# A change to a kernel

A Trainium2 kernel in raw Bass. Each change is traced through the code before it is run; then its result is given, and at the end why.

## The inputs

From the reference program:

~~~python
D_MODEL = 1024
BATCH = 1
SEQ = 256
DEPTH = 2
GRID_W = 64
CTX_LEN = 256
N_MIXERS = 2
N_SSD_LAYERS = (DEPTH + 1) // 2
N_ATTN_LAYERS = DEPTH // 2
EPS = 1e-6
SSM_EXPAND = 2
D_INNER = SSM_EXPAND * D_MODEL
SSM_HEADDIM = 64
SSM_HEADS = D_INNER // SSM_HEADDIM
SSM_STATE = 128
SSM_GROUPS = 4
SSM_HPG = SSM_HEADS // SSM_GROUPS
SSM_CONV = 5
SSM_CHUNK = 128
GN = SSM_GROUPS * SSM_STATE
CONV_DIM = D_INNER + 2 * GN
D_IN_PROJ = 2 * D_INNER + 2 * GN + 2 * SSM_HEADS
HEAD_DIM = 64
N_Q_HEADS = D_MODEL // HEAD_DIM
N_KV_HEADS = 4
GQA_GROUP = N_Q_HEADS // N_KV_HEADS
WINDOW = 128
ATTN_BLOCK = 128
ROPE_BASE = 10000.0
ROPE_PAIRS = HEAD_DIM // 4
QKV_DIM = (N_Q_HEADS + 2 * N_KV_HEADS) * HEAD_DIM
N_EXPERTS = 16
N_EXPERT_GROUPS = 4
EXPERTS_PER_GROUP = N_EXPERTS // N_EXPERT_GROUPS
TOPK_GROUPS = 1
TOP_K = 2
D_EXPERT = 512
D_SHARED = 512
kernel_name = 'hybrid_ssd_swa_moe_dit_prefix'
~~~

The reference program's inputs, by name, type and shape:

~~~text
x: float32 [1, 256, 1024]
c: float32 [1, 1024]
ctx: float32 [1, 256, 1024]
c_ctx: float32 [1024]
ada_w: float32 [2, 1024, 6144]
ada_b: float32 [2, 6144]
norm1_w: float32 [2, 1024]
norm2_w: float32 [2, 1024]
ssd_in_w: float32 [1, 1024, 5184]
ssd_conv_w: float32 [1, 5, 3072]
ssd_conv_b: float32 [1, 3072]
ssd_dt_bias: float32 [1, 2, 32]
ssd_a_log: float32 [1, 2, 32]
ssd_d: float32 [1, 32]
ssd_norm_w: float32 [1, 2048]
ssd_out_w: float32 [1, 2048, 1024]
attn_qkv_w: float32 [1, 1024, 1536]
attn_sink: float32 [1, 16]
attn_out_w: float32 [1, 1024, 1024]
router_w: float32 [1024, 16]
router_bias: float32 [16]
moe_w_gate: float32 [2, 16, 1024, 512]
moe_w_up: float32 [2, 16, 1024, 512]
moe_w_down: float32 [2, 16, 512, 1024]
shared_w_gate: float32 [2, 1024, 512]
shared_w_up: float32 [2, 1024, 512]
shared_w_down: float32 [2, 512, 1024]
final_norm_w: float32 [1024]
~~~

## The kernel

This version passes the check below. Parts that the changes do not touch are left out, as marked.

~~~python
from contextlib import ExitStack
import numpy as np
import concourse.bass as bass
from concourse import mybir
F32 = mybir.dt.float32
BF16 = mybir.dt.bfloat16
U32 = mybir.dt.uint32
ALU = mybir.AluOpType
ACT = mybir.ActivationFunctionType
AX = mybir.AxisListType
P = 128
D = 1024
KD = D // P
S = 256
T = 2 * S
NT = T // P
# ... lines 17 to 34 left out
NE = 16
FE = 512
CAP = [128, 96]
# ... lines 38 to 146 left out
def build(nc, a, out):
# ... lines 148 to 170 left out
    with ExitStack() as ctx:
# ... lines 172 to 190 left out
        flag = sb("flag", [1, 1], mybir.dt.int32)
# ... lines 192 to 216 left out
        ps = ctx.enter_context(nc.psum_tensor("ps", [P, 8, 512], F32))
# ... lines 218 to 266 left out
        sl = [[tmp[:, c + 16 * n:c + 16 * n + 16] for n in range(4)] for c in (5568, 3472)]
# ... lines 268 to 288 left out
        TOK = [T, S]
# ... lines 290 to 312 left out
        s_gu, s_sg, s_hid, s_sd, s_hT, s_yn4, s_yu = (
            [sem(f"{n}{l}") for l in range(2)] for n in ("gate_up", "silu_gate", "hidden", "shared_down", "hiddenT",
                                                         "expert_out", "expert_out_used"))
        s_mt8, s_mtv, s_mr, s_val, s_sel, s_rk, s_oh, s_ix, s_flag, s_gi = (
# ... lines 317 to 338 left out
        NOUT = [2 * NT, NT]
# ... lines 340 to 347 left out
        def dense_free(l, e, j):
            return (s_gu[l], KF * (e + 2)) if j < 4 else (s_yn4[l], NOUT[l] * (e + 1))
# ... lines 350 to 353 left out
        def choose(eng, l):
            eng.wait_ge(s_flag, l + 1)
            return eng.value_load(flag[0:1, 0:1], min_val=0, max_val=1) == 0
# ... lines 357 to 383 left out
            eng.wait_ge(s_w[u.slot], u.arrived + n * u.step)
        block = ctx.enter_context(nc.Block())
        @block.sync
        def _(sp_):
            sp_.dma_start(c32[:, :], a["c32"]).then_inc(s_const, 16)
            sp_.dma_start(c16f, a["c16"]).then_inc(s_const, 16)
            sp_.dma_start(erev[:, :], a["erev"]).then_inc(s_const, 16)
            packed = [(0, 0, a["ssd_conv_w"][0].rearrange("t (c p) -> (t c) p", p=P)),
                      (0, 120, a["final_norm_w"].rearrange("(c p) -> c p", p=P)),
                      (1, 0, a["ada_b"].rearrange("l (c p) -> (l c) p", p=P)),
                      (1, 96, a["norm1_w"].rearrange("l (c p) -> (l c) p", p=P)),
                      (1, 112, a["norm2_w"].rearrange("l (c p) -> (l c) p", p=P)),
                      (2, 0, a["ssd_norm_w"].rearrange("l (c p) -> (l c) p", p=P)),
                      (2, 16, a["ssd_conv_b"].rearrange("l (c p) -> (l c) p", p=P)),
                      (2, 40, a["c"].rearrange("l (c p) -> (l c) p", p=P)),
                      (2, 48, a["c_ctx"].rearrange("(c p) -> c p", p=P))]
            for i, r, src in packed:
                sp_.dma_start(packs[r:r + src.shape[0], i, :], src).then_inc(s_const, 16)
            sp_.dma_start(xtok[:, 0:2, :], a["x"][0].rearrange("(t p) n -> p t n", p=P)).then_inc(s_x, 16)
            sp_.dma_start(xtok[:, 2:4, :], a["ctx"][0].rearrange("(t p) n -> p t n", p=P)).then_inc(s_x, 16)
            held = {}
            def fetch(name, v):
                u = units[name][v]
                dst = room[u.slot] if name == "ada" else slot(u, KI if name == "out" else KD)
                sp_.dma_start(dst, unit_source(name, v)).then_inc(s_w[u.slot], 16)
            def load(name, v):
                n = units[name][v].slot
                if n in held:
                    sp_.wait_ge(*held[n])
                elif n >= EARLY_SLOTS:
                    sp_.wait_ge(s_sil, NCONV)
                    sp_.wait_ge(s_b4, B4["st", NG - 1, 5] + 1)
                    sp_.wait_ge(s_b3, B3["ada", ADA_Q - 1] + 1)
                fetch(name, v)
                held[n] = unit_free(name, v)
            def weights(u, j, gate, up, down):
                if j < 4:
                    for r, src in enumerate((gate, up)):
                        sp_.dma_start(pair_slot(u)[:, :, r, :], src[2 * j * P:2 * (j + 1) * P, :].rearrange("(k p) n -> p k n", p=P))\
                            .then_inc(s_w[u.slot], 16)
                else:
                    sp_.dma_start(slot(u, 2), down[(j - 4) * 2 * P:(j - 3) * 2 * P, :].rearrange("(k p) n -> p k n", p=P))\
                        .then_inc(s_w[u.slot], 16)
            def shared(l, name, j0):
                for j, u in enumerate(units[name]):
                    sp_.wait_ge(*held[u.slot])
                    weights(u, j0 + j, a["shared_w_gate"][l], a["shared_w_up"][l], a["shared_w_down"][l])
                    held[u.slot] = unit_free(name, j)
            def expert(l, s, js, free, w):
                for j in js:
                    u = units["x", l, s, j][0]
                    if u.slot in held:
                        sp_.wait_ge(*held[u.slot])
                    else:
                        sp_.wait_ge(s_gi, 3)
                    weights(u, j, *w)
                    held[u.slot] = free(l, s, j)
            def chosen(l, e):
                return [a[n][l, e].rearrange("o k n -> (o k) n") for n in ("moe_w_gate", "moe_w_up", "moe_w_down")]
            def static(l, e):
                return chosen(l, slice(e, e + 1))
            def permuted(s):
                return chosen(0, bass.ds(sp_.value_load(perm[0:1, s:s + 1], min_val=0, max_val=NE - 1), 1))
            def after(l, following, pairs_used):
                shared(l, f"sd{l}", 4)
                for name, v in following:
                    u = units[name][v]
                    sp_.wait_ge(*held[u.slot])
                    if pairs_used and u is units[order1[-1][0]][order1[-1][1]]:
                        sp_.wait_ge(s_acc[l], 2 * NT)
                    fetch(name, v)
                    held[u.slot] = unit_free(name, v)
            def moe(l, ahead, following):
                shared(l, f"sgu{l}", 0)
                for s in range(ahead):
                    expert(l, s, range(6), tiled_free, static(l, s))
                sparse = choose(sp_, l)
                at_branch = dict(held)
                with sp_.If(sparse):
                    for s in range(ahead, NE):
# ... lines 464 to 469 stand in the diff
                            held[units["x", l, s, j][0].slot] = dense_free(l, s, j)
                    for s in range(ahead, NE):
                        expert(l, s, range(6), dense_free, static(l, s))
                    after(l, following, False)
            for name, v in order:
                load(name, v)
            moe(0, 0, order1)
            moe(1, 1, [])
            for t in range(2):
                sp_.wait_ge(s_fo, t + 1)
                sp_.dma_start(out[0, t * P:(t + 1) * P, :], fin[:, t, :]).then_inc(s_fin, 16)
            sp_.wait_ge(s_fin, 32)
        @block.gpsimd
        def _(pool):
            pool.memset(ones[:, :], 1.0).then_inc(s_set, 1)
            pool.memset(mean[:, :], 1.0 / D).then_inc(s_set, 1)
            pool.memset(cs[:, :, :], 0.0).then_inc(s_set, 1)
            pool.wait_ge(s_const, 16 * n_consts)
            pool.tensor_copy(c16[:, :], c16f).then_inc(s_set, 1)
            pool.memset(mark[:, 7:8], 0.0).then_inc(s_set, 1)
            for n in range(2):
                pool.memset(pre[n][:, :, 0:PADS], 0.0).then_inc(s_set, 1)
                pool.memset(pre[n][:, :, PADS + S:SEG], 0.0).then_inc(s_set, 1)
            def heads(v, col):
                return v[:, col:col + HG].unsqueeze(2).to_broadcast([P, HG, HP])
            def per_head(v):
                return v.rearrange("p (h n) -> p h n", h=HG)
            def weighted(g, q):
                d, t = STATES[q]
                n = 6 * g + q
                pool.wait_ge(s_b3v, B3["TR", 8 + 4 * g + 3] + 1)
                if n >= 2:
                    pool.wait_ge(s_b4, B4["st", (n - 2) // 6, (n - 2) % 6] + 1)
                pool.tensor_tensor(per_head(wx[n % 2]), per_head(xs[g % 2][:, t, :]),
                                   heads(wdt[:, t, :], d * NH + g * HG), ALU.mult).then_inc(s_wx, 1)
            def weighted_dt(n):
                g, t = n // 4, TILE_ORDER[n % 4]
                pool.wait_ge(s_b3v, B3["TR", 8 + 4 * g + 3] + 1)
                if n:
                    pool.wait_ge(s_Y, n)
                for d in range(2):
                    pool.tensor_tensor(per_head(dtx[d]), per_head(xs[g % 2][:, t, :]),
                                       heads(dt[:, t, :], d * NH + g * HG), ALU.mult).then_inc(s_dtx, 1)
            def sum_y(n):
                g, i = divmod(n, 4)
                t = TILE_ORDER[i]
                pool.wait_ge(s_offv, off_index(n, DIRS[i][-1]) + 1)
                if len(DIRS[i]) == 2:
                    pool.tensor_tensor(yb[0], yb[0], yb[1], ALU.add).then_inc(s_pd, 1)
                    pool.wait_ge(s_pd, 2 * g + i - 1)
                pool.wait_ge(s_c, n + 1)
                xv = xT[:, 4 * g:4 * g + 4, t * P:(t + 1) * P]
                pool.tensor_tensor(xv, xv, yb[0].rearrange("p (h i) -> p h i", h=4), ALU.add).then_inc(s_y, 1)
            def add_squares(k):
                pool.wait_ge(s_sq2, k + 1)
                if k:
                    pool.wait_ge(s_ssq, k)
                    pool.tensor_tensor(ssq[:, :], ssq[:, :], sz[k % 2], ALU.add).then_inc(s_ssq, 1)
                else:
                    pool.tensor_copy(ssq[:, :], sz[0]).then_inc(s_ssq, 1)
            pool.wait_ge(s_wdt, 1)
            weighted(0, 0)
            weighted(0, 1)
            weighted_dt(0)
            for n in range(STEPS + 5):
                g, i = divmod(n, 4)
                if n + 1 < STEPS:
                    weighted_dt(n + 1)
                if n == 0 or (i == 3 and g + 1 < NG):
                    for q in range(2, 5):
                        weighted(g + (i == 3), q)
                if i == 2 and g + 1 < NG:
                    weighted(g + 1, 0)
                    weighted(g + 1, 1)
                if n < STEPS:
                    sum_y(n)
                if n >= 5:
                    add_squares(n - 5)
                if n == 0 or (i == 3 and g + 1 < NG):
                    weighted(g + (i == 3), 5)
            def moe_pool(l):
# ... lines 551 to 555 left out
                with pool.If(sparse):
# ... lines 557 to 559 left out
                    def gather(s):
                        C = step_rows(l, s)
                        pool.indirect_dma_start(Xg[l][s % 2][0:C, :], None, m_rows,
                                                bass.IndirectOffsetOnAxis(gidx[0:C, s:s + 1], 0),
# ... lines 564 to 566 left out
                    for s in range(NE):
                        C = step_rows(l, s)
# ... lines 569 to 576 left out
                        pool.indirect_dma_start(y_rows[l], bass.IndirectOffsetOnAxis(sidx[0:C, s:s + 1], 0),
                                                Y[s % 2][0:C, :], None, bounds_check=2 * T - 1, oob_is_err=False)\
# ... lines 579 to 582 left out
        def _(act):
# ... lines 584 to 735 left out
            def rowsT_act(l, s):
                C = step_rows(l, s)
                act.wait_ge(s_xt[l], s + 1)
                act.copy(XgT[l][:, 0:4 * C], ps[:, 6, 0:4 * C]).then_inc(s_xa[l], 1)
# ... lines 740 to 837 left out
        def _(pe):
# ... lines 839 to 1093 left out
            def moe_pe(l):
# ... lines 1095 to 1117 left out
                def dense_down(e):
                    for r in range(NOUT[l]):
                        t, c = r // 2, r % 2
                        y = NOUT[l] * (e - 1) + r
                        if y >= 4:
                            pe.wait_ge(s_yu[l], y - 3)
# ... lines 1124 to 1133 left out
                def turn_rows(s):
                    C = step_rows(l, s)
                    pe.wait_ge(s_gx[l][s % 2], 16 * (s // 2 + 1))
                    for k in range(KD):
                        ins = pe.transpose(ps[:, 6 + k // 4, (k % 4) * C:(k % 4 + 1) * C], Xg[l][s % 2][0:C, k * P:(k + 1) * P],
                                           ident[0:C, 0:C])
                    ins.then_inc(s_xt[l], 1)
                def tiled_gate_up(s):
                    C = step_rows(l, s)
# ... lines 1143 to 1148 left out
                    for k in range(KD):
# ... lines 1150 to 1152 left out
                        for g in range(C // 32):
                            for c in range(4):
                                ins = pe.matmul(tiled_gu[32 * c:32 * c + 32, g, :].rearrange("p (r n) -> p r n", r=2),
                                                XgT[l][:, k * C + 32 * g:k * C + 32 * g + 32],
# ... lines 1157 to 1171 left out
                    if s:
                        pe.wait_ge(s_ya[l], s)
                        pe.wait_ge(s_yd[l], s)
                    for k in range(KF):
                        u = units["x", l, s, 4 + k // 2][0]
                        if k % 2 == 0:
                            arrived(pe, u)
                        for g in range(step_rows(l, s) // 32):
                            for c in range(4):
                                ins = pe.matmul(tiled_y[32 * c:32 * c + 32, g, :], hiddenT[l][:, g, 32 * k:32 * k + 32],
                                                slot(u, 2)[:, k % 2, c * UC:(c + 1) * UC],
                                                start=(k == 0 and g % 2 == 0), stop=(k == KF - 1), skip_group_check=True)
                        if k % 2:
                            ins.then_inc((s_y42, s_dn)[k // 2][l], 1)
                def shared_down(taken):
                    for u in units[f"sd{l}"]:
                        arrived(pe, u)
                    for k in (0, 1, 2, 5, 6, 7, 3, 4):
                        if k == 3:
                            taken()
                        for f in range(KF):
                            ins = pe.matmul(ps[:, k, 0:n], slot(units[f"sd{l}"][f // 2], 2)[:, f % 2, k * P:(k + 1) * P],
                                            hid[:, f, 0:n], start=(f == 0), stop=False, skip_group_check=True)
                    ins.then_inc(s_sd[l], 1)
                def turn_sum(ready):
                    for t in range(nt):
                        ready(t)
                        for k in range(KD):
                            ins = pe.matmul(ps[:, k, t * P:(t + 1) * P], acc[:, t, k * P:(k + 1) * P], ident,
                                            start=False, stop=(t == nt - 1), skip_group_check=True)
                            if t == nt - 1:
                                ins.then_inc(s_mt, 1)
                C = CAP[l]
                hidden_chunk(0, 0)
                for r in range(2 * nt):
                    if r >= 2:
                        pe.wait_ge(s_mtv, 8 * l + r - 1)
                    for k in range(4):
                        kk = 4 * (r % 2) + k
                        ins = pe.transpose(ps[:, (4, 7)[r % 2], k * P:(k + 1) * P], aT[:, kk, (r // 2) * P:(r // 2 + 1) * P], ident)
                    ins.then_inc(s_mt8, 1)
                hidden_chunk(0, 1)
                pe.wait_ge(s_sel, l + 1)
                sel = [rt[12][:, t * NE:(t + 1) * NE] for t in range(nt)]
                for t in range(nt):
                    for q in range(t + 1):
                        pe.matmul(ps[:, 6, t * NE:(t + 1) * NE], tri_f if q == t else ones[:, :], sel[q],
                                  start=(q == 0), stop=(q == t))
                for q in range(nt):
                    ins = pe.matmul(ps[:, 6, 64:64 + NE], ones[:, :], sel[q], start=(q == 0), stop=(q == nt - 1))
                ins.then_inc(s_rk, 1)
                hidden_chunk(0, 2)
                pe.wait_ge(s_oh, 4 * l + nt)
                pe.wait_ge(s_val, 18 * l + 18)
                for e in range(NE):
                    for t in range(nt):
                        ins = pe.matmul(ps[0:C, 5, 3 * e:3 * e + 3], onehot[l][:, t, e, 0:C], val[l][:, t, e, :],
                                        start=(t == 0), stop=(t == nt - 1))
                ins.then_inc(s_ix, 1)
                hidden_chunk(0, 3)
                pe.wait_ge(s_mtv, 8 * l + 2 * nt)
                pe.wait_ge(s_gi, 3 * l + 1)
                sparse = choose(pe, l)
                with pe.If(sparse):
                    turn_rows(0)
                    for s in range(NE):
                        tiled_gate_up(s)
                        if s + 1 < NE:
                            turn_rows(s + 1)
                        tiled_turn(s)
                        tiled_down(s)
                    def out_taken():
                        pe.wait_ge(s_ya[l], NE)
                        pe.wait_ge(s_yd[l], NE)
                    shared_down(out_taken)
                    turn_sum(lambda t: pe.wait_ge(s_acc[l], 2 * t + 2))
                with pe.Else():
                    for e in range(1, NE + 1):
                        for f in range(KF):
                            hidden_chunk(e, f)
                        dense_down(e)
                    pe.wait_ge(s_mr, 16 * (l + 1))
                    pe.wait_ge(s_yf[l], 2)
                    shared_down(lambda: pe.wait_ge(s_yu[l], NOUT[l] * NE))
                    turn_sum(lambda t: pe.wait_ge(s_yu[l], NOUT[l] * NE))
            mean_square(1, T, 3)
            moe_pe(0)
            pe.wait_ge(s_h2, KD)
            mean_square(2, T, 7)
            pe.wait_ge(s_a, 3 * KD)
            arrived(pe, units["k"][0])
            w = slot(units["k"][0])
            for m in range(2):
                for k in range(KD):
                    ins = pe.matmul(ps[:, 4 + m, :], w[:, k, m * P:(m + 1) * P], aT[:, k, :],
                                    start=(k == 0), stop=(k == KD - 1))
            ins.then_inc(s_kv, 1)
            def rotate_k():
                pe.wait_ge(s_kc, 2)
                pe.matmul(ps[:, 4, :].rearrange("p (c n) -> p c n", c=2), rope_m, KT[:, :, 0:S], start=True, stop=True)\
                    .then_inc(s_rot, 1)
            def rotate_q(c):
                pe.wait_ge(s_qc, c + 1)
                pe.matmul(ps[:, c, :], rope_m, QT[:, 2 * c:2 * c + 2, :], start=True, stop=True).then_inc(s_rot, 1)
            for c in range(4):
                u = units["q"][c]
                arrived(pe, u)
                w = slot(u)
                for r in range(2):
                    for k in range(KD):
                        ins = pe.matmul(ps[:, c, r * S:(r + 1) * S], w[:, k, r * P:(r + 1) * P], aT[:, k, 0:S],
                                        start=(k == 0), stop=(k == KD - 1))
                ins.then_inc(s_q, 1)
                if c:
                    rotate_q(c - 1)
                else:
                    rotate_k()
            arrived(pe, units["v"][0])
            pe.wait_ge(s_rs, 6)
            w = slot(units["v"][0])
            for t in range(NT):
                for k in range(KD):
                    ins = pe.matmul(ps[:, 6 + t // 2, (t % 2) * UC:(t % 2 + 1) * UC], aT[:, k, t * P:(t + 1) * P],
                                    w[:, k, :], start=(k == 0), stop=(k == KD - 1))
                if t % 2:
                    ins.then_inc(s_kv, 1)
                if t == 0:
                    rotate_q(3)
            def scores(i):
                b, p = divmod(i, QH // 2)
                kv = p // 2
                if i < 2:
                    pe.wait_ge(s_rp, 3 + 2 * i)
                if i == 0:
                    pe.wait_ge(s_kx, 32)
                if i >= 2:
                    pe.wait_ge(s_p, 2 * i - 2)
                for w in range(2):
                    lo = slice(w * HD, (w + 1) * HD)
                    keys = KT if kv % 2 == w else KX
                    pe.matmul(ps[:, 2 * (i % 2) + w, :], QT[lo, p, b * P:(b + 1) * P], keys[lo, kv // 2, :], start=True, stop=False)
                c = (1 - b) * P
                for w in range(2):
                    ins = pe.matmul(ps[:, 2 * (i % 2) + w, c:c + P], identb, amask[b][:, c:c + P], start=False, stop=True)
                ins.then_inc(s_sc, 1)
            def turn_probs(i):
                for w in range(2):
                    pe.wait_ge(s_p, 2 * i + w + 1)
                    if i:
                        pe.wait_ge((s_pta, s_ptd)[w], i)
                    for j in range(NT):
                        ins = pe.transpose(ps[:, 4 + w, j * P:(j + 1) * P], pr[i % 2][:, w, j * P:(j + 1) * P], ident)
                    ins.then_inc(s_pt, 1)
            def pv(g):
                kv = g % 4
                pe.wait_ge(s_pta, 2 * g + 2)
                pe.wait_ge(s_ptd, 2 * g + 2)
                if g >= 2:
                    pe.wait_ge(s_pvv, g - 1)
                elif g == 0:
                    pe.wait_ge(s_vv, 2)
                for j in range(NT):
                    for w in range(2):
                        ins = pe.matmul(ps[w * HD:(w + 1) * HD, 6 + g % 2, 0:2 * P], V[:, j, kv * HD:(kv + 1) * HD],
                                        prT[g % 2][:, j, w, :, :], start=(j == 0), stop=(j == NT - 1))
                ins.then_inc(s_pv, 1)
            for i in range(QH + 2):
                if i < QH:
# ... lines 1340 to 1379 left out
        def _(dve):
# ... lines 1381 to 1580 left out
                    take4(takes[-1])
                if n + AHEAD < NCONV:
                    conv(n + AHEAD)
                if n % 4 == 1 and step:
                    modulation(n // 4 + 2)
            for m in range(KD):
                dve.wait_ge(s_op, m + 1)
                if m == 0:
                    dve.wait_ge(s_rsy, 1)
                    link(dve.tensor_scalar(rstd[:, :], ps[:, 3, :], D / (4.0 * DI), EPS, ALU.mult, ALU.add))
                    dve.reciprocal(rstd[:, :], rstd[:, :]).then_inc(s_rsy, 1)
                    dve.wait_ge(s_rsy, 3)
                link(dve.tensor_tensor(yb[m % 2], ps[:, 4 + m % 4, :], rstd[:, :], ALU.mult))
                for q in range(2):
                    ins = dve.scalar_tensor_tensor(out=hT[:, m, q * S:(q + 1) * S], in0=yb[m % 2][:, q * S:(q + 1) * S],
                                                   scalar=mod[:, 0, 16 + m, q:q + 1], in1=hT[:, m, q * S:(q + 1) * S],
                                                   op0=ALU.mult, op1=ALU.add)
                ins.then_inc(s_h1, 1)
            def route(l):
                nt = TOK[l] // P
                n = nt * NE
                def v(i, m=n):
                    return rt[i][:, 0:m]
                def e3(i):
                    return rt[i][:, 0:n].rearrange("p (t e) -> p t e", e=NE)
                def g4(i):
                    return rt[i][:, 0:n].rearrange("p (g e) -> p g e", e=4)
                def tg(i):
                    return rt[i][:, 0:4 * nt].rearrange("p (t g) -> p t g", g=4)
                dve.wait_ge(s_rs1, l + 1)
                link(dve.tensor_tensor(e3(1), e3(0), rb[:, :].unsqueeze(1).to_broadcast([P, nt, NE]), ALU.add))
                b = g4(1)
                gs, pair = rt[2][:, 0:4 * nt], rt[3][:, 0:4 * nt]
                first = True
                for i in range(4):
                    for j in range(i + 1, 4):
                        o = gs if first else pair
                        link(dve.tensor_tensor(o.unsqueeze(2), b[:, :, i:i + 1], b[:, :, j:j + 1], ALU.add))
                        if not first:
                            link(dve.tensor_tensor(gs, gs, pair, ALU.max))
                        first = False
                best, eq = rt[4][:, 0:nt], tg(5)
                link(dve.tensor_reduce(best, tg(2), AX.X, ALU.max))
                link(dve.tensor_tensor(eq, tg(2), best.unsqueeze(2).to_broadcast([P, nt, 4]), ALU.is_equal))
                link(dve.tensor_tensor(eq, eq, erev[:, NE:NE + 4].unsqueeze(1).to_broadcast([P, nt, 4]), ALU.mult))
                link(dve.tensor_reduce(best, eq, AX.X, ALU.max))
                link(dve.tensor_tensor(eq, eq, best.unsqueeze(2).to_broadcast([P, nt, 4]), ALU.is_equal))
                gm = rt[5][:, 0:4 * nt].unsqueeze(2).to_broadcast([P, 4 * nt, 4])
                link(dve.tensor_tensor(g4(6), b, gm, ALU.mult))
                link(dve.tensor_scalar(rt[7][:, 0:4 * nt], rt[5][:, 0:4 * nt], -1.0, -NEG, ALU.add, ALU.mult))
                link(dve.tensor_tensor(g4(6), g4(6), rt[7][:, 0:4 * nt].unsqueeze(2).to_broadcast([P, 4 * nt, 4]), ALU.add))
                for i in range(2):
                    o = 8 + i
                    link(dve.tensor_reduce(best, e3(6), AX.X, ALU.max))
                    link(dve.tensor_tensor(e3(o), e3(6), best.unsqueeze(2).to_broadcast([P, nt, NE]), ALU.is_equal))
                    link(dve.tensor_tensor(e3(o), e3(o), erev[:, 0:NE].unsqueeze(1).to_broadcast([P, nt, NE]), ALU.mult))
                    link(dve.tensor_reduce(best, e3(o), AX.X, ALU.max))
                    link(dve.tensor_tensor(e3(o), e3(o), best.unsqueeze(2).to_broadcast([P, nt, NE]), ALU.is_equal))
                    if i == 0:
                        link(dve.scalar_tensor_tensor(out=v(6), in0=v(8), scalar=NEG, in1=v(6), op0=ALU.mult, op1=ALU.add))
                dve.tensor_tensor(v(12), v(8), v(9), ALU.add).then_inc(s_sel, 1)
                wl = wk[:, :, 0:nt]
                for i in range(2):
                    link(dve.tensor_tensor(v(10 + i), v(8 + i), v(0), ALU.mult))
                    link(dve.tensor_reduce(wl[:, i, :], e3(10 + i), AX.X, ALU.add))
                link(dve.tensor_tensor(best, wl[:, 0, :], wl[:, 1, :], ALU.add))
                link(dve.reciprocal(rt[13][:, 0:nt], best))
                link(dve.tensor_tensor(wl, wl, rt[13][:, 0:nt].unsqueeze(1).to_broadcast([P, 2, nt]), ALU.mult))
                dve.wait_ge(s_sel, l + 1)
                link(dve.tensor_tensor(v(8), v(12), v(0), ALU.mult))
                link(dve.tensor_tensor(comb[:, 0:nt, :], e3(8), rt[13][:, 0:nt].unsqueeze(2).to_broadcast([P, nt, NE]),
                                       ALU.mult))
            def place(l):
                nt, C = TOK[l] // P, CAP[l]
                dve.wait_ge(s_rk, l + 1)
                link(dve.tensor_tensor(rank[l][:, 0:nt * NE], ps[:, 6, 0:nt * NE], rt[12][:, 0:nt * NE], ALU.mult))
                for t in range(nt):
                    dve.tensor_tensor(onehot[l][:, t, :, 0:C], iota1[:, 0:C].unsqueeze(1).to_broadcast([P, NE, C]),
                                      rank[l][:, t * NE:(t + 1) * NE].unsqueeze(2).to_broadcast([P, NE, C]), ALU.is_equal)\
                        .then_inc(s_oh, 1)
# ... lines 1661 to 1667 stand in the diff
                                       ALU.is_ge))
                link(dve.tensor_reduce(pos1, pprod, AX.X, ALU.add))
                link(dve.tensor_tensor(permT, pos1.unsqueeze(1).to_broadcast([P, NE, NE]), rank1.unsqueeze(2).to_broadcast([P, NE, NE]),
                                       ALU.is_equal))
                link(dve.tensor_tensor(pprod, permT, erev[:, 0:NE].unsqueeze(1).to_broadcast([P, NE, NE]), ALU.mult))
                link(dve.tensor_reduce(names, pprod, AX.X, ALU.add))
                link(dve.tensor_scalar(perm[0:1, :], names[0:1, :], -1.0, float(NE), ALU.mult, ALU.add))
                link(dve.tensor_scalar(over, pos1, BIG + 0.5, -32.0, ALU.is_lt, ALU.mult))
                link(dve.scalar_tensor_tensor(out=over, in0=count, scalar=-96.0, in1=over, op0=ALU.add, op1=ALU.add))
# ... lines 1677 to 1683 stand in the diff
                dve.tensor_copy(slots[l][0:C, :, :], ps[0:C, 5, 0:3 * NE].rearrange("p (e v) -> p e v", e=NE)).then_inc(s_gi, 1)
                dve.wait_ge(s_gi, 3 * l + 1)
                f, emp, row, k512 = (sl[l][n][0:C, :].unsqueeze(2) for n in range(4))
                link(dve.scalar_tensor_tensor(out=f, in0=slots[l][0:C, :, 1:2], scalar=float(P), in1=slots[l][0:C, :, 0:1],
                                              op0=ALU.mult, op1=ALU.add))
                link(dve.tensor_scalar(emp, f, 0.0, float(EMPTY), ALU.is_equal, ALU.mult))
                link(dve.scalar_tensor_tensor(out=row, in0=f, scalar=-float(P), in1=emp, op0=ALU.add, op1=ALU.add))
                if l:
                    dve.tensor_copy(gidx[0:C, 0:NE], sl[l][2][0:C, :]).then_inc(s_gi, 1)
                    dve.scalar_tensor_tensor(out=sidx[0:C, 0:NE].unsqueeze(2), in0=slots[l][0:C, :, 2:3], scalar=float(T), in1=row,
                                             op0=ALU.mult, op1=ALU.add).then_inc(s_gi, 1)
                    return
                link(dve.tensor_tensor(pprod, permT, sl[l][2].unsqueeze(1).to_broadcast([P, NE, NE]), ALU.mult))
                link(dve.tensor_reduce(sl[l][0], pprod, AX.X, ALU.add))
                dve.tensor_copy(gidx[:, :], sl[l][0]).then_inc(s_gi, 1)
                link(dve.scalar_tensor_tensor(out=k512, in0=slots[l][:, :, 2:3], scalar=float(T), in1=row, op0=ALU.mult, op1=ALU.add))
                link(dve.tensor_tensor(pprod, permT, sl[l][3].unsqueeze(1).to_broadcast([P, NE, NE]), ALU.mult))
                link(dve.tensor_reduce(sl[l][1], pprod, AX.X, ALU.add))
                dve.tensor_copy(sidx[:, :], sl[l][1]).then_inc(s_gi, 1)
            def rowsT_dve(l, s):
                C = step_rows(l, s)
                dve.wait_ge(s_xt[l], s + 1)
                dve.tensor_copy(XgT[l][:, 4 * C:8 * C], ps[:, 7, 0:4 * C]).then_inc(s_xd[l], 1)
            def tiled_dve(l, s):
                G = step_rows(l, s) // 32
                dve.wait_ge(s_sg2[l], s + 1)
                if s:
                    dve.wait_ge(s_gf2[l], s)
                dve.tensor_tensor(product[l][:, 0:G, :], gated[l][:, 0:G, :], tiled_gu[:, 0:G, P:2 * P], ALU.mult).then_inc(s_hid2[l], 1)
                if s + 1 < NE:
                    rowsT_dve(l, s + 1)
                dve.wait_ge(s_dn[l], s + 1)
                dve.wait_ge(s_yf[l], s + 1)
                for c in range(2, 4):
                    for g in range(G):
                        ins = dve.tensor_copy(Y[s % 2][32 * g:32 * g + 32, 256 * c:256 * c + 256], tiled_y[32 * c:32 * c + 32, g, :])
                ins.then_inc(s_yd[l], 1)
            def moe_dve(l):
                n = TOK[l]
                nt = n // P
                def chunk(e, f):
                    dve.wait_ge(s_sg[l], KF * e + f + 1)
                    dve.tensor_tensor((hidD if e else hid)[:, f, 0:n], sg[f % 2][:, 0:n], ps[:, 2 * (f % 2) + 1, 0:n], ALU.mult)\
                        .then_inc(s_hid[l], 1)
                def outputs(e, w):
                    for r in range(NOUT[l]):
                        t, c = r // 2, r % 2
                        y = NOUT[l] * (e - 1) + r
                        dve.wait_ge(s_yn4[l], y + 1)
                        o = acc[:, t, c * 512:(c + 1) * 512]
                        if e > 1:
                            dve.wait_ge(s_yu[l], y - NOUT[l] + 1)
                        dve.scalar_tensor_tensor(out=o, in0=ps[:, 4 + r % 4, :], scalar=w[:, t, :],
                                                 in1=o, op0=ALU.mult, op1=ALU.add).then_inc(s_yu[l], 1)
                route(l)
                dve.wait_ge(s_val, 18 * l + 17)
                dve.tensor_copy(val[l][:, 0:nt, :, 2:3], rt[9][:, 0:nt * NE].rearrange("p (t e v) -> p t e v", e=NE, v=1))\
                    .then_inc(s_val, 1)
                chunk(0, 0)
                chunk(0, 1)
                place(l)
                chunk(0, 2)
                indices(l)
                chunk(0, 3)
                sparse = choose(dve, l)
                with dve.If(sparse):
                    rowsT_dve(l, 0)
                    for s in range(NE):
                        tiled_dve(l, s)
                    for t in range(nt):
                        dve.wait_ge(s_yp[l][t], 16)
                        dve.tensor_scalar(acc[:, t, :], ypair[:, t, 0, :], wk[:, 0, t:t + 1], None, ALU.mult).then_inc(s_acc[l], 1)
                        dve.wait_ge(s_acc[l], 2 * t + 1)
                        dve.scalar_tensor_tensor(out=acc[:, t, :], in0=ypair[:, t, 1, :], scalar=wk[:, 1, t:t + 1],
                                                 in1=acc[:, t, :], op0=ALU.mult, op1=ALU.add).then_inc(s_acc[l], 1)
                with dve.Else():
                    dve.wait_ge(s_mr, 16 * (l + 1))
                    dve.memset(acc[:, 0:nt, :], 0.0).then_inc(s_acc[l], 1)
                    dve.wait_ge(s_acc[l], 1)
                    for e in range(1, NE + 1):
# ... lines 1764 to 1859 left out
~~~

## The check

Each version is built for the chip and then run in the instruction-level simulator with its race detector on. The run must end, and the outputs must be finite and agree with the reference within bounds. A version can fail by a data race, a semaphore race, a deadlock, NaN or inf, wrong values, a read of memory that it has not written, or a refusal by the build. The simulator fills memory that was never written with NaN and refuses most reads of bytes that still belong to an earlier tile. The race detector takes semaphore waits and drains, with what follows from them, as order. Queue order serves between TensorE's matmuls and transposes, except in the row-tile case below; on another engine it does not order a compute instruction's write after an earlier compute instruction's read, whatever the distance. It also counts as data races, when nothing orders them, two engines on one PSUM bank and 32-partition quadrant, reads included; two matmuls from different row tiles of one tiling mode into one bank and quadrant; and two Pool instructions in which different Q7 cores both read or both write the same 16 partitions, the cores being counted from each operand's start partition. A wait on an engine's compute instruction covers its earlier compute instructions. Most reads of SBUF or PSUM bytes last written under another tensor's name are refused, padding included.

## Change 1, to the kernel above

~~~diff
--- before.py
+++ after.py
@@ -464,6 +464,7 @@
                         expert(l, s, range(6), tiled_free, static(l, s) if l else permuted(s))
                     after(l, following, True)
                 with sp_.Else():
+                    held.clear()
                     held.update(at_branch)
                     for s in range(ahead):
                         for j in range(6):
@@ -1661,7 +1662,7 @@
                 count = ps[:, 6, 64:64 + NE]
                 if l:
                     link(dve.tensor_reduce(sl[l][0][0:1, 0:1], count[0:1, :], AX.X, ALU.max))
-                    dve.tensor_scalar(flag[0:1, 0:1], sl[l][0][0:1, 0:1], float(C), None, ALU.is_gt).then_inc(s_flag, 1)
+                    dve.tensor_scalar(flag[0:1, 0:1], sl[l][0][0:1, 0:1], 0.0, None, ALU.is_gt).then_inc(s_flag, 1)
                     return
                 link(dve.scalar_tensor_tensor(out=key, in0=count, scalar=32.0, in1=erev[:, 0:NE], op0=ALU.mult, op1=ALU.add))
                 link(dve.tensor_tensor(pprod, key.unsqueeze(1).to_broadcast([P, NE, NE]), key.unsqueeze(2).to_broadcast([P, NE, NE]),
@@ -1677,7 +1678,7 @@
                 link(dve.tensor_scalar(key, pos1, NE - SMALL + 0.5, 32.0, ALU.is_gt, ALU.mult))
                 link(dve.tensor_tensor(key, key, over, ALU.add))
                 link(dve.tensor_reduce(sl[l][0][0:1, 0:1], key[0:1, :], AX.X, ALU.max))
-                dve.tensor_scalar(flag[0:1, 0:1], sl[l][0][0:1, 0:1], 0.0, None, ALU.is_gt).then_inc(s_flag, 1)
+                dve.tensor_scalar(flag[0:1, 0:1], sl[l][0][0:1, 0:1], -1000.0, None, ALU.is_gt).then_inc(s_flag, 1)
             def indices(l):
                 C = CAP[l]
                 dve.wait_ge(s_ix, l + 1)
~~~

### Trace

1. Hunks.
 - `held.clear()` in SP's Else: a build-time dict of slot releases; SP waits before weight DMAs.
 - Layer 1 flag: threshold `float(C)` (96) becomes 0.0; [1,1] int32 `flag`, `s_flag`.
 - Layer 0 flag: threshold 0.0 becomes -1000.0; same cell and semaphore.

2. Which branch runs? `choose` takes the If when flag == 0. Layer 1: the largest expert count is above 0, since every token selects two experts, so flag is 1. Layer 0: `over` is count-96 plus 0 or -32, so at least -128, and `key` adds 0 or 32. The maximum exceeds -1000, so flag is 1. Both layers take Else on every engine. The operands keep dtype and shape, so only the immediate changed.

3. Does `held.clear()` leave a slot unguarded? The If body is traced first and adds `tiled_free` entries. `update(at_branch)` alone would keep entries for slots absent at the branch, whose counts the dense path might never reach. After the clear, an absent slot takes `sp_.wait_ge(s_gi, 3)`. In layer 0 `indices` increments `s_gi` three times (slots, gidx, sidx) on DVE, before its `choose`. The wait is met.

4. Do dense releases count right? `dense_free` gives (`s_gu`, 4*(e+2)) for j < 4: the shared chunks give 4, and expert 0 brings the total to 8 = 4*2. For j >= 4 it gives `NOUT*(e+1)`: layer 0, 8 after the first expert, 128 after the last. Layer 1 has ahead = 1, and the Else rewrites expert 0's six slots to `dense_free`. Consistent.

5. Does the first dense output meet routing reads in banks 4 to 7? PE passed `s_mtv >= 8l + 2nt` and `s_gi >= 3l+1`. The latter follows DVE's copy out of bank 5 and its earlier reads of bank 6. These waits order the start.

6. PSUM in the dense steady state, layer 0, NOUT = 8. DVE reads output r from `ps[:, 4 + r % 4, :]`, after `s_yn4 >= y+1`, and increments `s_yu`. Before output y, PE waits `s_yu >= y-3`: y = 4 needs 1, which frees bank 4; y = 64 needs 61; the last, y = 127, needs 124. Each wait frees exactly the bank about to be written. When the last output has been issued, PE therefore knows only that outputs 0 to 123 were read. Outputs 124 to 127 lie in banks 4, 5, 6, 7 and may be unread.

7. What follows on PE? `s_mr >= 16`, `s_yf[0] >= 2`, then `shared_down(lambda: pe.wait_ge(s_yu[l], NOUT[l] * NE))`. Its loop is `for k in (0, 1, 2, 5, 6, 7, 3, 4)`, and `taken()` runs only at k == 3. So k = 5, 6, 7 write `ps[:, k, 0:n]`, n = 512 on 128 partitions, before `s_yu >= 128`. Those are the banks DVE reads for y = 125, 126, 127.

8. Can another wait close it? `s_mr` counts a DMA of 16, also awaited by DVE before its first output. The incrementing lines of `s_yf` are left out; `tiled_dve` waits `s_yf >= s+1`, so the first two counts already serve steps 0 and 1, which reads as initial buffer freedom rather than completion of output 127. `arrived` for the sd units depends on weight DMAs, whose SP waits for expert slots are `s_gu` or `s_yn4`, PE progress and not DVE reads. `turn_sum` waits for `s_yu` only later. No printed wait orders the reads of banks 5 to 7 before the writes.

9. Is it a conflict by the chip's rule? The PSUM page of the Trainium skill states that a TensorE write and a VectorE access on one bank and quadrant at once raise a collision, with no arbitration. A matmul with `start=True` also overwrites bytes DVE must still read. Banks 0 to 2, 12 matmuls, come first and give time, but time is not order. The sparse path does not have this: `out_taken` sits before banks 3 and 4, and its outputs are not read from 4 + r % 4.

10. The flag cell: Pool reads it in layer 0 and, in dense, performs no gathers afterwards; DVE rewrites it in layer 1. Whether another Pool signal orders this lies in omitted lines, so it stays open.

11. Ranking: the bank 5 to 7 overlap at the end of layer 0's dense path is structural and is met before layer 1. No deadlock shows in the printed counts, and the dense arithmetic would give right values if ordered. The forecast is a data race between PE's shared-down matmuls and DVE's last output reads.

Verdict before the run: it fails with a data race (chance of passing: 14 in 100).

### Result

The version failed with a data race.

~~~text
PsumBankConflict: PSUM bank conflict (core 0): PE WRITE(ps) and the earlier DVE READ(ps) both use PSUM bank 5, partitions 0-31, and nothing orders them: the earlier instruction is DVE instruction #662 and engine PE is only synchronized with DVE instructions through #660.
Prior Instruction I-18538 : DVE TensorScalarPtr wait:S[expert_out_used0]>=118 out=[dt.float32@big_set+2560:[[8192, 128], [1, 512]]] in=[dt.float32@ps_set+2560:[[4096, 128], [1, 512]], dt.float32@comb_set+47:[[64, 128], [1, 1]], dt.float32@big_set+2560:[[8192, 128], [1, 512]]] op0=AluOpType.mult reverse0=False op1=AluOpType.add reverse1=False apply_transpose=False is_tensor_scalar_addr=False is_scalar_tensor_tensor=True is_tensor_tensor_scan=False negate_second_output=False  update:S[expert_out_used0]++1
Current Instruction I-11495 :  PE Matmult out=[dt.float32@ps_set+2560:[[4096, 128], [1, 512]]] in=[dt.float32@big_set+4096:[[8192, 128], [1, 512]], dt.float32@ring_set+640:[[12288, 128], [1, 128]]] start_tensor_calc=True stop_tensor_calc=False tile_size=(128, 128) tile_position=(0, 0) 
~~~

## Trying a fix

Steps 6 and 7 found this fault. Bank 5 is k = 5 of `shared_down`; DVE #662, waiting `expert_out_used0` >= 118 = y - 7, is output y = 125. PE's last wait, `s_yu` >= 124, covers only through y = 123, which is #660.

~~~diff
--- before.py
+++ after.py
@@ -1254,5 +1254,6 @@
                     pe.wait_ge(s_mr, 16 * (l + 1))
                     pe.wait_ge(s_yf[l], 2)
-                    shared_down(lambda: pe.wait_ge(s_yu[l], NOUT[l] * NE))
+                    pe.wait_ge(s_yu[l], NOUT[l] * NE)
+                    shared_down(lambda: None)
                     turn_sum(lambda t: pe.wait_ge(s_yu[l], NOUT[l] * NE))
             mean_square(1, T, 3)
~~~

The wait for 128 in layer 0 and 64 in layer 1 now precedes every shared-down matmul, so DVE's last reads of banks 4 to 7 are ordered first. Those counts come from outputs already issued by PE, so no new cycle arises. The remaining risk is a fault hidden behind this one: the dense branch of layer 1, the rewritten `flag` cell, or the slot releases after `held.clear()`, parts of which rest on left-out lines. Chance of passing: 71 in 100.

The patched version passed the check.

The pass confirms that PE lacked a sufficient `s_yu` wait before the shared-down matmuls into banks 5 to 7. It does not test the `held.clear()` hunk alone, and the patched version was not run on a chip. The patch cures the fault and keeps the whole change. It gives up the overlap of the matmuls into banks 0 to 2 with DVE's last reads. The same line serves layer 1. The waits in the dense `turn_sum` stay redundant, as they were when the same wait stood at k == 3.

## Why change 1 failed

The rule is the check's own: two engines on one PSUM bank and 32-partition quadrant need an order, reads included. The PSUM page agrees. The dense lines also stand in the passing kernel, where the flag was likely 0, so that Else did not run. On a chip this could raise a `PSUM_COLLISION` error and give wrong data, depending on timing (not run).

The trace in hindsight. The forecast was right, and steps 6 and 7 decided it.

Step 8 inferred the meaning of `s_yf` from `tiled_dve`, its incrementing lines being left out. The result confirms that it does not order PE after DVE's last dense reads. Step 10 left the rewriting of `flag` open. The patched version passes with the same rewriting, so the check finds no fault there. It also passes with `held.clear()`, which agrees with steps 3 and 4 without testing that hunk alone.

To carry over. When a change forces a fallback branch to run, recount that branch's tail: compare the last rolling wait on a PSUM ring with the number of reads issued, and check, in the actual write order, that each reused bank is written only after a wait that covers its last read.
